# A change to a kernel

A Trainium2 kernel in Tile. Each change is traced through the code before it is run; then its result is given, and at the end why.

## The inputs

From the reference program:

~~~python
D_MODEL = 1024
BATCH = 1
SEQ = 512
DEPTH = 2
RET_HEADS = 4
RET_DK = 128
RET_DV = 128
FOX_HEADS = 8
FOX_DH = 64
D_FF = 2816
CHUNK = 128
Q_BLOCK = 128
ROPE_BASE = 10000.0
EPS = 1e-6
RET_QK = RET_HEADS * RET_DK
RET_V = RET_HEADS * RET_DV
FOX_W = FOX_HEADS * FOX_DH
IN_SPLITS = (RET_QK, RET_QK, RET_V, RET_V, FOX_W, FOX_W, FOX_W, FOX_HEADS, D_MODEL, D_MODEL)
IN_COLS = sum(IN_SPLITS)
BLOCK = 128
NORM_EPS = 1e-6
SWA_WINDOW = 128
SWA_HEADS = 4
SWA_KV_HEADS = 2
SWA_HEAD_DIM = 64
CONV_WIDTH = 256
CONV_K = 3
MLA_HEADS = 4
MLA_Q_RANK = 256
MLA_KV_RANK = 128
MLA_NOPE_DIM = 64
MLA_ROPE_DIM = 32
MLA_V_DIM = 64
ROPE_THETA = 10000.0
SB_HEADS = 4
SB_HEAD_DIM = 64
GROUP_WIDTH = 256
N_GROUPS = 4
D_MIX = GROUP_WIDTH * N_GROUPS
A_Q = SWA_HEADS * SWA_HEAD_DIM
A_KV = SWA_KV_HEADS * SWA_HEAD_DIM
SB_W = SB_HEADS * SB_HEAD_DIM
D_IN = int(sum(IN_SIZES))
SPLIT_IDX = [int(v) for v in np.cumsum(IN_SIZES)[:-1]]
_drawn_inputs = setup_inputs
def setup_inputs(seed=0):
    out = dict(first_inputs(seed))
    for name, value in second_inputs(seed + 1).items():
        if name != "x":
            out[name + "_2"] = value
    return out
def setup_inputs(seed=0):
    import zlib
    import numpy as np
    out = dict(_drawn_inputs(seed))
    spreads = {}
    factors = {'ret_norm': 3.362,
     'norm_ffn2': 2.733,
     'attn_sinks_2': 8.0,
     'conv_b_2': 8.0,
     'mla_q_norm_2': 5.922,
     'mla_kv_norm_2': 3.596}
    for name, (base, spread) in spreads.items():
        noise = np.random.default_rng([zlib.crc32(name.encode()), seed]).standard_normal(out[name].shape)
        drawn = base * np.exp(spread * noise) if base else spread * noise
        out[name] = __import__('jax').numpy.asarray(drawn.astype(out[name].dtype))
    for name, factor in factors.items():
        out[name] = (out[name] * factor).astype(out[name].dtype)
    return out
~~~

## The kernel

This version passes the check below. Parts that the changes do not touch are left out, as marked.

~~~python
from contextlib import ExitStack
import numpy as np
import concourse.bass as bass
import concourse.tile as tile
from concourse import mybir
from concourse._compat import with_exitstack
F32 = mybir.dt.float32
F32R = mybir.dt.float32r
I32 = mybir.dt.int32
AF = mybir.ActivationFunctionType
ALU = mybir.AluOpType
AX = mybir.AxisListType
PSUM = bass.MemoryType.PSUM
P = 128
S = 512
D = 1024
NK = 8
NF = 22
EPS = 1e-6
NEG = -1.0e30
SMALL = {}
# ... lines 22 to 44 left out
N_SMALL = _small_layout()
# ... lines 46 to 50 left out
def weave(main, fill, ratio):
    acc = 0.0
    for _ in main:
        acc += ratio
        while acc >= 1.0:
            acc -= 1.0
            if next(fill, None) is None:
                acc = -1e9
    drain(fill)
def drain(gen):
    for _ in gen:
        pass
def chain(*gens):
    for g in gens:
        yield from g
class Net:
    def __init__(self, ctx, tc, a):
# ... lines 68 to 70 left out
        self.cp = en(tc.tile_pool(name="const", bufs=1))
        self.xp = en(tc.tile_pool(name="xp", bufs=1))
        self.xgp = en(tc.tile_pool(name="xgp", bufs=16))
# ... lines 74 to 76 left out
        self.tp = en(tc.tile_pool(name="tp", bufs=6))
        self.rp = en(tc.tile_pool(name="rp", bufs=1))
        self.sp = en(tc.tile_pool(name="sp", bufs=2))
        self.ps = en(tc.tile_pool(name="ps", bufs=4, space=PSUM))
# ... lines 81 to 86 left out
        self.one = self.onesf[:, 0:1]
    def constants(self):
# ... lines 89 to 91 left out
        self.smul = cp.tile([P, P], F32, name="smul")
# ... lines 93 to 102 left out
    def t(self, name="t"):
        return self.tp.tile([P, S], F32, tag="t", name=name)
    PS_BUFS = {"mm": 3, "s": 2, "tp": 2, "pv": 1}
    def pst(self, tag, name="ps"):
        return self.ps.tile([P, S], F32, tag=tag, bufs=self.PS_BUFS[tag], name=name)
    def mmps(self):
        return self.pst("mm", "mmps")
    def col(self, name, i):
        o, _ = SMALL[name]
# ... lines 112 to 115 left out
    def weights(self, src, n=1024):
        nc = self.nc
        raw = self.wr.tile([P, WC], F32, tag="raw", name="wraw")
        nc.sync.dma_start(out=raw[:, :n], in_=src)
        m = n // 2
        halves = []
        for i in range(2):
            r = raw[:, i * m:i * m + m]
            hi = self.wh.tile([P, WC // 2], F32R, tag="hi", name="whi")[:, :m]
            nc.scalar.copy(hi, r)
            lo = self.wl.tile([P, WC // 2], F32R, tag="lo", name="wlo")[:, :m]
            nc.vector.tensor_tensor(out=lo, in0=r, in1=hi.bitcast(F32), op=ALU.subtract)
            halves.append((hi, lo))
        def get(c, w):
            hi, lo = halves[c // m]
            c %= m
            return hi[:, c:c + w], lo[:, c:c + w]
        return get
    def acc(self, out, items, start=True, stop=True):
        mm = self.nc.tensor.matmul
        n = len(items)
        for i, (lh, ll, rh, rl) in enumerate(items):
            mm(out, lhsT=lh, rhs=rh, start=start and i == 0, stop=False)
            mm(out, lhsT=lh, rhs=rl, start=False, stop=False)
            mm(out, lhsT=ll, rhs=rh, start=False, stop=stop and i == n - 1)
    def split(self, hi, lo, src):
        self.nc.scalar.copy(hi, src)
        self.nc.vector.tensor_tensor(out=lo, in0=src, in1=hi.bitcast(F32), op=ALU.subtract)
    def split_scaled(self, hi, lo, src, scale):
        self.nc.scalar.activation(hi, src, AF.Copy, scale=scale)
        self.nc.vector.scalar_tensor_tensor(out=lo, in0=src, scalar=scale, in1=hi.bitcast(F32),
                                            op0=ALU.mult, op1=ALU.subtract)
    def rsqrt(self, out, ms, n):
        nc = self.nc
        y = self.sp.tile([P, 16], F32, tag="ny", name="ny")[:, :n]
        b = self.sp.tile([P, 16], F32, tag="nb", name="nb")[:, :n]
        nc.vector.tensor_scalar(out=y.bitcast(I32), in0=ms.bitcast(I32), scalar1=-0.5, scalar2=1597463007.0,
                                op0=ALU.mult, op1=ALU.add)
        for it in range(3):
            nc.vector.tensor_tensor(out=b, in0=y, in1=y, op=ALU.mult)
            nc.vector.scalar_tensor_tensor(out=b, in0=b, scalar=-0.5, in1=ms, op0=ALU.mult, op1=ALU.mult)
            nc.vector.scalar_tensor_tensor(out=out if it == 2 else y, in0=b, scalar=1.5, in1=y,
                                           op0=ALU.add, op1=ALU.mult)
    def colsum(self, out, sq):
        for j in range(4):
            self.nc.tensor.matmul(out[:, j:j + 1], lhsT=sq[:, 128 * j:128 * j + 128], rhs=self.one,
                                  start=True, stop=True)
    def bcast(self, out_ps, r):
        for j in range(4):
            self.nc.tensor.transpose(out_ps[:, 128 * j:128 * j + 128], r[:, j:j + 1].to_broadcast([P, P]), self.identf)
    def smallcol(self, tag, n=4):
        return self.sp.tile([P, n], F32, tag=tag, name=tag)
    def norm_begin(self):
        self.xg = []
        self.sq = None
        self.sq2 = None
    def norm_tile(self, k, gain, second=None):
        hi = self.xgp.tile([P, S], F32R, tag="xg", name="xh")
        lo = self.xgp.tile([P, S], F32R, tag="xg", name="xl")
        self.split_scaled(hi, lo, self.x[k], gain)
        self.xg.append((hi, lo))
        self.sq = self.add_square(self.sq, self.x[k])
        if second is not None:
            self.sq2 = self.add_square(self.sq2, self.x[k], scale=second)
    def add_square(self, acc, src, scale=1.0):
        nc = self.nc
        if acc is None:
            acc = self.t("sqa")
            nc.scalar.activation(acc, src, AF.Square, scale=scale)
            return acc
        q = self.t("sq")
# ... lines 187 to 193 stand in the diff
        ms = self.smallcol("ms")
# ... lines 195 to 200 stand in the diff
        self.bcast(b, r)
        t = (pool or self.rp).tile([P, S], F32, tag=tag, name=tag)
        self.nc.scalar.copy(t, b)
        return t
    def norm_end(self):
        self.rs = self.rs_from(self.sq, D, "rs")
# ... lines 207 to 214 stand in the diff
    def ffn(self, w_in, w_out, next_gain, last=False, first=False):
# ... lines 216 to 229 stand in the diff
                        self.constants()
                    self.norm_end()
                    rsb = self.rsb
                t1 = self.t("t1")
                nc.vector.tensor_tensor(out=t1, in0=pa, in1=rsb, op=ALU.mult)
                nc.scalar.activation(t1, t1, AF.Silu)
                t2 = self.t("t2")
                nc.vector.tensor_tensor(out=t2, in0=pb, in1=rsb, op=ALU.mult)
                nc.vector.tensor_tensor(out=t2, in0=t1, in1=t2, op=ALU.mult)
                hi = up.tile([P, S], F32R, tag="u", bufs=2 * NF, name="uh")
# ... lines 240 to 247 left out
            for m in range(8):
                ps = self.mmps()
                for k in range(NF):
                    if n % 8 == 0:
                        wt = self.weights(w_out[n // 8])
                    self.acc(ps, [wt(128 * (n % 8), 128) + us[k]], start=k == 0, stop=k == NF - 1)
                    n += 1
                nc.vector.scalar_tensor_tensor(out=self.x[m], in0=ps, scalar=0.5, in1=self.x[m], op0=ALU.mult, op1=ALU.add)
                if last:
# ... lines 257 to 262 stand in the diff
        if bias is not None:
            nc.vector.tensor_tensor_reduce(out=t, in0=ps, in1=bias, scale=1.0, scalar=-3.0e38, op0=ALU.add, op1=ALU.max, accum_out=mx)
            src = t
        else:
            nc.vector.tensor_reduce(out=mx, in_=ps, axis=AX.X, op=ALU.max)
            src = ps
        sm = self.sp.tile([P, 1], F32, tag="sm", bufs=4, name="sm")
# ... lines 270 to 276 stand in the diff
        T = {}
        def place(e, i):
            key, o = ((("a", e), 0), (("m",), 256 * e), (("a", e), 128), (("b", e), 0))[i]
            if key not in T:
                T[key] = prob()
            return T[key][:, o:o + 128 * (i + 1)]
        def logits(i):
            n = 128 * (i + 1)
            sc = [self.pst("s", "sc")[:, :n] for _ in range(2)]
            ops = []
# ... lines 287 to 296 left out
        def bank(kb, half, pv):
            qs = [i for i in (2 * half, 2 * half + 1) if i >= kb]
            w = 128 * len(qs)
            tp = self.pst("tp", "ptp")[:, :2 * w]
# ... lines 301 to 306 left out
            vh, vl = v_of(kb)
            o3 = pv.rearrange("p (e c) -> p e c", e=2)[:, :, 256 - w:]
            h3, l3 = (v.rearrange("p (e c) -> p e c", e=2) for v in (hi, lo))
            self.acc(o3, [(vh, vl, h3, l3)], start=kb == 0, stop=kb == 2 * half + 1)
        for half in range(2):
# ... lines 312 to 314 left out
            pv = self.pst("pv", "pv")
# ... lines 316 to 319 left out
    def mix(self, l, next_gain):
        nc, a = self.nc, self.a
        xg = self.xg
        w = a["mix_w"][l]
        C = {"rq": 0, "rk": 4, "rg": 8, "fq": 12, "fk": 16, "gr": 20, "gf": 28}
        with self.tc.tile_pool(name="mix", bufs=1) as mp:
            BUFS = {"A": 10, "c": 2, "v": 8, "qk": 10, "pt": 8, "raw": 8, "gt": 4}
# ... lines 327 to 346 left out
            rs, rsb = self.rs, self.rsb
# ... lines 348 to 373 left out
            cs = mt("A", F32, "cosr")
# ... lines 375 to 461 left out
            yt = {}
            def fox_attn(p):
                bias = []
# ... lines 465 to 486 left out
            def gate(nm, m, tile_of):
                ps = self.proj(w[C[nm] + m], xg)
                g = tile_of()
                nc.vector.tensor_tensor(out=g, in0=ps, in1=rsb, op=ALU.mult)
                nc.scalar.activation(g, g, AF.Tanh, scale=0.5)
                gates[nm, m] = g
                yield 1
            drain(ret_proj(0))
            drain(ret_proj(1))
            weave(chain(*(ret_attn(h) for h in range(2))), chain(ret_proj(2), ret_proj(3)), 0.4)
            weave(chain(*(ret_attn(h) for h in range(2, 4))), chain(ret_gate(0), ret_gate(1)), 0.3)
            drain(chain(ret_gate(2), ret_gate(3)))
            drain(chain(fv_proj(0), fv_proj(1), ret_norm(), fox_proj(0), fox_proj(1)))
# ... lines 500 to 503 left out
            drain(gate("gf", 0, lambda: self.t("g")))
            for i in range(8):
                src = raw[i] if i < 4 else yt[i - 4]
# ... lines 507 to 510 left out
            for m in range(8):
                for nm in ("gr", "gf"):
                    if (nm, m) not in gates:
                        drain(gate(nm, m, lambda: self.t("g")))
                th = [gates["gr", m], gates["gf", m]]
                wo = self.weights(a["mix_o"][l][m])
                pr = self.mmps()
# ... lines 518 to 532 left out
    def reduce_angle(self, ang, shape_of):
        nc = self.nc
        k, kh = shape_of(F32, "k"), shape_of(F32R, "kh")
        khf = kh.bitcast(F32)
        two_pi = 2.0 * np.pi
        c1 = round(two_pi * 2 ** 9) / 2 ** 9
        c2 = round((two_pi - c1) * 2 ** 21) / 2 ** 21
        c3 = two_pi - c1 - c2
        for _ in range(2):
            nc.vector.tensor_scalar(out=k, in0=ang, scalar1=1.0 / two_pi, scalar2=12582912.0, op0=ALU.mult, op1=ALU.add)
            nc.vector.tensor_scalar(out=k, in0=k, scalar1=12582912.0, scalar2=None, op0=ALU.subtract)
            nc.vector.tensor_copy(kh, k)
            nc.vector.tensor_tensor(out=k, in0=k, in1=khf, op=ALU.subtract)
            for c in (c1, c2, c3):
                for v in (khf, k):
                    nc.vector.scalar_tensor_tensor(out=ang, in0=v, scalar=-float(c), in1=ang, op0=ALU.mult, op1=ALU.add)
        lim = 3.1415925
        nc.vector.tensor_scalar(out=ang, in0=ang, scalar1=lim, scalar2=-lim, op0=ALU.min, op1=ALU.max)
    def trig(self, cos, sin, ang):
        nc = self.nc
        nc.scalar.activation(cos, ang, AF.Abs)
        nc.vector.tensor_scalar(out=cos, in0=cos, scalar1=-1.0, scalar2=float(np.pi / 2), op0=ALU.mult, op1=ALU.add)
        nc.scalar.activation(cos, cos, AF.Sin)
# ... lines 556 to 584 stand in the diff
        xg = self.xg
        w = a["hyb_w"][l]
# ... lines 587 to 593 stand in the diff
            res, sq = [], None
            for i in range(n):
                ps = self.proj(w[i0 + i], xg)
                hi, lo = ht("qk"), ht("qk")
                self.split_scaled(hi, lo, ps, self.col(gains, i))
                res.append((hi, lo))
                sq = self.add_square(sq, ps)
            return res, sq
        cq, sqq = latent(C["cq"], 2, f"nq{l}")
        if l == 0:
            rs0 = self.rs_from(self.sq, D, "rs0")
            cs = self.pst("tp", "cs1")
# ... lines 606 to 613 left out
            rsb = self.bc_sbuf(rs)
        else:
            self.norm_end()
            rs, rsb = self.rs, self.rsb
# ... lines 618 to 628 left out
        dv = [(ht("v"), ht("v")) for _ in range(2)]
        kr = self.t("kr")[:, :128].rearrange("p (j c) -> p j c", j=4)
        for tt in range(4):
            sl = slice(128 * tt, 128 * tt + 128)
            self.split_scaled(avh[:, sl], avl[:, sl], kvb[tt][:, 0:128], rs[:, tt:tt + 1])
            c = slice(256 * (tt % 2), 256 * (tt % 2) + 256)
            self.split_scaled(dv[tt // 2][0][:, c], dv[tt // 2][1][:, c], kvb[tt][:, 128:384], rs[:, tt:tt + 1])
# ... lines 636 to 638 left out
        k1, k2 = kr[:, :, 0:16], kr[:, :, 16:32]
        for o, u, v, op in ((ko[:, :, 0:16], k1, k2, ALU.subtract), (ko[:, :, 16:32], k2, k1, ALU.add)):
            nc.vector.tensor_tensor(out=kt, in0=v, in1=self.sink, op=ALU.mult)
            nc.vector.tensor_tensor(out=o, in0=u, in1=self.cosk, op=ALU.mult)
            nc.vector.tensor_tensor(out=o, in0=o, in1=kt, op=op)
# ... lines 644 to 650 stand in the diff
        r2 = self.smallcol("r2")
        nc.vector.tensor_tensor(out=r2, in0=rs, in1=rs, op=ALU.mult)
        ms = self.smallcol("ms8", 8)
        for i, width in enumerate((256, 128)):
            nc.vector.scalar_tensor_tensor(out=ms[:, 4 * i:4 * i + 4], in0=cs[:, 4 * i:4 * i + 4], scalar=1.0 / width, in1=r2,
                                           op0=ALU.mult, op1=ALU.mult)
        nc.vector.tensor_scalar(out=ms, in0=ms, scalar1=EPS, scalar2=None, op0=ALU.add)
        rl = self.smallcol("rl", 8)
        self.rsqrt(rl, ms, 8)
        for i in range(2):
            nc.vector.tensor_tensor(out=rl[:, 4 * i:4 * i + 4], in0=rl[:, 4 * i:4 * i + 4], in1=rs, op=ALU.mult)
        rqb = self.bc_sbuf(rl[:, 0:4], "rsb2", rbp)
# ... lines 663 to 669 stand in the diff
            nc.vector.tensor_tensor(out=g, in0=ps, in1=rsb, op=ALU.mult)
            th = self.t("th")
            tanhs.append(nc.scalar.activation(th, g, AF.Tanh, scale=0.5))
# ... lines 673 to 689 stand in the diff
            if scale == 1.0:
                nc.vector.tensor_tensor(out=t, in0=ps, in1=rsb, op=ALU.mult)
            else:
                nc.vector.scalar_tensor_tensor(out=t, in0=ps, scalar=scale, in1=rsb, op0=ALU.mult, op1=ALU.mult)
            hi, lo = ht("qk"), ht("qk")
            self.split(hi, lo, t)
            return hi, lo
        aq = [scaled(w[C["aq"] + j], 1.0) for j in range(2)]
        akh, akl = scaled(w[C["ak"]], 1.0)
        sk = self.cols(f"snk{l}")
# ... lines 700 to 706 stand in the diff
                ks = slice(128 * (i + 1) - n, 128 * (i + 1))
                prs = []
                for g in range(2):
                    bs = slice(64 * g, 64 * g + 64)
                    sc = self.pst("s", "asc")
                    for j in range(2):
                        mm(sc[:, 256 * j:256 * j + n], lhsT=ident, rhs=self.r["swa"][:, 256 - n:256], start=j == 0, stop=False)
                    for j in range(2):
                        self.acc(sc[:, 256 * j:256 * j + n], [(aq[j][0][bs, qs], aq[j][1][bs, qs], akh[bs, ks], akl[bs, ks])],
# ... lines 716 to 718 left out
                    sm = self.sp.tile([P, 2], F32, tag="asm", bufs=4, name="asm")
                    es = self.sp.tile([P, 2], F32, tag="aes", bufs=4, name="aes")
                    nc.vector.tensor_reduce(out=mx, in_=sc3, axis=AX.X, op=ALU.max)
                    nc.vector.tensor_tensor(out=mx, in0=mx, in1=sk8[:, 2 * g:2 * g + 2], op=ALU.max)
                    nc.vector.tensor_scalar(out=mx, in0=mx, scalar1=-0.125, scalar2=None, op0=ALU.mult)
                    pr = ht("pr", F32)
                    for j in range(2):
                        nc.scalar.activation(pr[:, 256 * j:256 * j + n], sc[:, 256 * j:256 * j + n], AF.Exp, bias=mx[:, j:j + 1],
                                             scale=0.125, accum_out=sm[:, j:j + 1])
                    nc.vector.tensor_tensor(out=es, in0=mx, in1=sk[:, 2 * g:2 * g + 2], op=ALU.add)
                    nc.scalar.activation(es, es, AF.Exp)
# ... lines 730 to 737 stand in the diff
                for c in range(n // 128):
                    tp = self.pst("tp", "atp")
                    for h in range(4):
                        o = 256 * (h % 2) + 128 * c
                        nc.tensor.transpose(tp[:, 128 * h:128 * h + 128], prs[h // 2][:, o:o + 128], self.identf)
                    hi, lo = ht("pt"), ht("pt")
                    self.split(hi, lo, tp)
                    kb = i + 1 - n // 128 + c
                    ks = slice(128 * kb, 128 * kb + 128)
                    self.acc(pv, [(avh[:, ks], avl[:, ks], hi, lo)], start=c == 0, stop=c == n // 128 - 1)
                    yield 1
                for g in range(2):
                    bs = slice(64 * g, 64 * g + 64)
                    nc.scalar.copy(ya[bs, :, qs], pv[bs, 256 * g:256 * g + 256].rearrange("p (j c) -> p j c", j=2))
            group(0, [ya[:, 0], ya[:, 1]])
        mla = {}
        def mla_values():
            mla["uq"] = self.weights(a["hyb_uq"][l], 768)
            wkv = self.weights(a["hyb_ukv"][l], 512)
            mv = [(ht("v"), ht("v")) for _ in range(2)]
            for half in range(2):
                ps = self.mmps()
                for e in range(2):
                    sl = slice(256 * half + 128 * e, 256 * half + 128 * e + 128)
                    self.acc(ps[:, 256 * e:256 * e + 256], [(ckv[0][0][:, sl], ckv[0][1][:, sl]) + wkv(256, 256)])
                for e in range(2):
                    c = slice(256 * e, 256 * e + 256)
                    tt = 2 * half + e
                    self.split_scaled(mv[half][0][:, c], mv[half][1][:, c], ps[:, c], rl[:, 4 + tt:5 + tt])
            mla["v"] = mv
            for p in range(2):
                kps = self.mmps()
                self.acc(kps, [wkv(128 * p, 128) + ckv[0]])
# ... lines 771 to 800 stand in the diff
            def evac(half, pv):
                for e in range(2):
                    nc.scalar.copy(yt[rows(e), 256 * half:256 * half + 256], pv[rows(e), 256 * e:256 * e + 256])
            def v_of(kb):
                c = 256 * (kb % 2) + 128 * p
                hi, lo = mla["v"][kb // 2]
                return hi[:, c:c + 128], lo[:, c:c + 128]
            yield from self.causal_pair(
                lambda e, q: tuple(v[0:96, q] for v in mla["q", 2 * p + e]),
# ... lines 810 to 877 stand in the diff
            u = self.t("cu")
            nc.vector.tensor_tensor(out=u, in0=ps, in1=rsb, op=ALU.mult)
            nc.vector.tensor_tensor(out=u, in0=u, in1=rsb, op=ALU.mult)
            yield 1
# ... lines 882 to 888 stand in the diff
            yield 1
            ps = self.proj(w[C["bb"] + i], xg)
            nc.vector.tensor_tensor(out=u, in0=ps, in1=rsb, op=ALU.mult)
# ... lines 892 to 930 stand in the diff
            os_.append(o)
        pb = self.bc_sbuf(self.rs_from(sq, D, "rsp"))
        if l == 0:
            self.norm_begin()
        for k in range(NK):
# ... lines 936 to 947 left out
def tile_kernel(ctx: ExitStack, tc: tile.TileContext, a: dict, out: bass.AP):
# ... lines 949 to 953 left out
    with tc.tile_pool(name="hyb", bufs=1) as hp, tc.tile_pool(name="rbp", bufs=2) as rbp:
# ... lines 955 to 969 left out
def _rope_table():
    half = 64
    inv = np.power(10000.0, -np.arange(0, 128, 2).astype(np.float64) / 128).astype(np.float32)
    ang = (np.arange(S, dtype=np.float32)[None, :] * inv[:, None]).astype(np.float64)
# ... lines 974 to 996 left out
def _layout(inp):
# ... lines 998 to 1022 left out
    sm = np.zeros((P, N_SMALL), np.float32)
# ... lines 1024 to 1035 left out
    order = np.concatenate([np.arange(64) + 64 * h for h in (0, 2, 1, 3)])
    full = np.concatenate([order, np.arange(256, 1024)])
    for l in range(2):
# ... lines 1039 to 1043 left out
        put(f"cw{l}", colsof(f["conv_w_2"][l].reshape(-1)))
        put(f"cb{l}", colsof(f["conv_b_2"][l]))
        put(f"snk{l}", f["attn_sinks_2"][l][None, :])
    w = f["w_in_2"]
    names = ("aq", "ak", "av", "bb", "bc", "bx", "cq", "ckv", "kr", "dq", "dk", "dv", "gate")
    o = np.cumsum([0, 256, 128, 128, 256, 256, 256, 256, 128, 32, 256, 256, 256, 1024])
    part = {n: w[:, :, o[i]:o[i + 1]] for i, n in enumerate(names)}
    part["aq"] = part["aq"][:, :, order]
    part["gate"] = part["gate"][:, :, full]
# ... lines 1053 to 1064 stand in the diff
    frq[:, 0:16] = fr
    frq[:, 16] = np.tile(fr, 8)
    frq[:, 17] = np.tile(np.repeat([-1.0, 1.0], 16), 4)
    a["frq"] = frq
    a["small"] = sm
    a["cst"] = _consts()
    return a
_OUT = ((NK, P, S), "float32")
# ... lines 1073 to 1087 left out
~~~

## The check

Each version is built for the chip and then run in the instruction-level simulator with its race detector on. The run must end, and the outputs must be finite and agree with the reference within bounds. A version can fail by a data race, a semaphore race, a deadlock, NaN or inf, wrong values, a read of memory that it has not written, or a refusal by the build. The simulator fills memory that was never written with NaN and refuses most reads of bytes that still belong to an earlier tile. Tile gives a tile its slot at its first write; tiles of one tag take their slots in the order in which the code first writes them, while other ready work may be reordered; a deadlock over slots is found when the kernel is built.

## Change 1, to the kernel above

~~~diff
--- before.py
+++ after.py
@@ -187,7 +187,7 @@
         nc.scalar.activation(q, src, AF.Square, scale=scale)
         nc.gpsimd.tensor_tensor(out=acc, in0=acc, in1=q, op=ALU.add)
         return acc
-    def rs_from(self, sq, width, tag):
+    def rs_from(self, sq, width, tag, times=None):
         nc = self.nc
         cs = self.pst("tp", "cs")
         self.colsum(cs, sq)
@@ -195,6 +195,8 @@
         nc.vector.tensor_scalar(out=ms, in0=cs[:, 0:4], scalar1=1.0 / width, scalar2=EPS, op0=ALU.mult, op1=ALU.add)
         r = self.smallcol(tag)
         self.rsqrt(r, ms, 4)
+        if times is not None:
+            nc.vector.tensor_scalar(out=r, in0=r, scalar1=times, scalar2=None, op0=ALU.mult)
         return r
     def bc_sbuf(self, r, tag="rsb", pool=None):
         b = self.pst("pv", "bc")
@@ -207,8 +209,8 @@
         self.rsb = self.bc_sbuf(self.rs)
     def items(self, w, xs, base=0):
         return [w(base + 128 * k, 128) + xs[k] for k in range(len(xs))]
-    def proj(self, src, xs=None):
-        w = self.weights(src)
+    def proj(self, src, xs=None, w=None):
+        w = w or self.weights(src)
         ps = self.mmps()
         self.acc(ps, self.items(w, xs or self.xg))
         return ps
@@ -216,14 +218,18 @@
         nc = self.nc
         with self.tc.tile_pool(name="ffn", bufs=1) as up:
             us = []
+            w0 = None
             if first:
                 self.norm_begin()
                 for k in range(NK):
                     nc.sync.dma_start(out=self.x[k], in_=self.a["xT"][k])
+                    if k == 0:
+                        w0 = self.weights(w_in[0])
+                for k in range(NK):
                     self.norm_tile(k, self.col("nf10", k))
             xg = self.xg
             for i in range(NF):
-                pa = self.proj(w_in[2 * i], xg)
+                pa = self.proj(w_in[2 * i], xg, w0 if i == 0 else None)
                 pb = self.proj(w_in[2 * i + 1], xg)
                 if i == 0:
                     if first:
@@ -257,6 +263,11 @@
                     self.norm_tile(m, self.gfp[:, m:m + 1], self.col("nfin", m))
                 else:
                     self.norm_tile(m, next_gain(m))
+    def scale_rows(self, t, r, on_act):
+        if on_act:
+            self.nc.scalar.activation(t, t, AF.Copy, scale=r)
+        else:
+            self.nc.vector.tensor_scalar(out=t, in0=t, scalar1=r, scalar2=None, op0=ALU.mult)
     def softmax(self, ps, t, scale, bias=None):
         nc = self.nc
         mx = self.sp.tile([P, 1], F32, tag="mx", bufs=4, name="mx")
@@ -270,7 +281,7 @@
         nc.vector.tensor_scalar(out=mx, in0=mx, scalar1=-scale, scalar2=None, op0=ALU.mult)
         nc.scalar.activation(t, src, AF.Exp, bias=mx, scale=scale, accum_out=sm)
         nc.vector.reciprocal(out=sm, in_=sm)
-        nc.vector.tensor_scalar(out=t, in0=t, scalar1=sm, scalar2=None, op0=ALU.mult)
+        self.scale_rows(t, sm, bias is None)
     def causal_pair(self, q_of, k_of, v_of, scale, bias, prob, ptile, evac):
         nc = self.nc
         mm = nc.tensor.matmul
@@ -556,29 +567,27 @@
         nc.scalar.activation(sin, ang, AF.Sin)
     def rope_tables(self, hp):
         nc, a = self.nc, self.a
-        R = slice(64, 96)
         frq = hp.tile([P, 18], F32, name="frq")
-        nc.scalar.dma_start(out=frq, in_=a["frq"])
+        nc.sync.dma_start(out=frq, in_=a["frq"])
         pi = self.t("pi")
-        nc.scalar.dma_start(out=pi[R].bitcast(I32), in_=a["posb"])
-        cq = hp.tile([P, S], F32, name="cosq")
-        self.cosq, self.krf = cq[R], cq[0:32]
-        self.sinq = hp.tile([P, S], F32, name="sinq")[R]
+        nc.sync.dma_start(out=pi.bitcast(I32), in_=a["posb"])
+        self.cosq = hp.tile([P, S], F32, name="cosq")
+        self.sinq = hp.tile([P, S], F32, name="sinq")
         ang = self.sinq
-        nc.vector.tensor_copy(ang, pi[R].bitcast(I32))
-        nc.vector.tensor_scalar(out=ang, in0=ang, scalar1=frq[R, 16:17], scalar2=None, op0=ALU.mult)
-        self.reduce_angle(ang, lambda dt, n: self.tp.tile([P, S], dt, tag="t", name=n)[R])
+        nc.vector.tensor_copy(ang, pi.bitcast(I32))
+        nc.vector.tensor_scalar(out=ang, in0=ang, scalar1=frq[:, 16:17], scalar2=None, op0=ALU.mult)
+        self.reduce_angle(ang, lambda dt, n: self.tp.tile([P, S], dt, tag="t", name=n))
         self.trig(self.cosq, self.sinq, ang)
-        nc.vector.tensor_scalar(out=self.sinq, in0=self.sinq, scalar1=frq[R, 17:18], scalar2=None, op0=ALU.mult)
+        nc.vector.tensor_scalar(out=self.sinq, in0=self.sinq, scalar1=frq[:, 17:18], scalar2=None, op0=ALU.mult)
         pc = hp.tile([P, 4], I32, name="pc")
-        nc.scalar.dma_start(out=pc, in_=a["posc"])
+        nc.sync.dma_start(out=pc, in_=a["posc"])
         pf = hp.tile([P, 4], F32, name="pf")
         nc.vector.tensor_copy(pf, pc)
         self.cosk = hp.tile([P, 4, 16], F32, name="cosk")
         self.sink = hp.tile([P, 4, 16], F32, name="sink")
         nc.vector.tensor_tensor(out=self.sink, in0=pf.unsqueeze(2).to_broadcast([P, 4, 16]),
                                 in1=frq[:, 0:16].unsqueeze(1).to_broadcast([P, 4, 16]), op=ALU.mult)
-        self.reduce_angle(self.sink, lambda dt, n: hp.tile([P, 4, 16], dt, name=n))
+        self.reduce_angle(self.sink, lambda dt, n: self.tp.tile([P, S], dt, tag="t", name=n)[:, :64].rearrange("p (j c) -> p j c", j=4))
         self.trig(self.cosk, self.sink, self.sink)
     def hybrid(self, l, hp, rbp, out):
         nc, a = self.nc, self.a
@@ -587,7 +596,7 @@
         ident = self.r["ident"]
         mm = nc.tensor.matmul
         C = {"cq": 0, "ckv": 2, "aq": 3, "ak": 5, "dq": 6, "dk": 8, "bb": 10, "bc": 12, "bx": 14, "gate": 16}
-        BUFS = {"qk": 14, "v": 10, "y": 8, "pt": 6, "pr": 8}
+        BUFS = {"qk": 13, "v": 10, "y": 8, "pt": 6, "pr": 8}
         def ht(tag, dt=F32R, name=None):
             return hp.tile([P, S], dt, tag=tag, bufs=BUFS[tag], name=name or tag)
         def latent(i0, n, gains):
@@ -644,7 +653,8 @@
         krp = self.pst("tp", "krp")
         for tt in range(4):
             nc.tensor.transpose(krp[0:32, 128 * tt:128 * tt + 128], ko[:, tt], self.identf)
-        nc.scalar.copy(self.krf, krp[0:32])
+        krf = self.t("krf")
+        nc.scalar.copy(krf[0:32], krp[0:32])
         cs = self.pst("tp", "cs2")
         self.colsum(cs[:, 0:4], sqq)
         self.colsum(cs[:, 4:8], sqkv)
@@ -663,7 +673,6 @@
         rkvb = self.bc_sbuf(rl[:, 4:8], "rsb2", rbp)
         y = [None] * 8
         tanhs = []
-        gms = self.smallcol("gms", 16)
         def gate(i):
             ps = self.proj(w[C["gate"] + i], xg)
             g = self.t("g")
@@ -673,17 +682,24 @@
             y[i] = ht("y", F32)
             nc.vector.scalar_tensor_tensor(out=y[i], in0=th, scalar=1.0, in1=g, op0=ALU.add, op1=ALU.mult)
             yield 1
+        zs = {}
         def group(gi, ts):
             sq = None
-            for i, t in enumerate(ts):
+            for t in ts:
                 sq = self.add_square(sq, t)
-            cs = self.pst("tp", "gcs")
-            self.colsum(cs, sq)
-            nc.vector.tensor_scalar(out=gms[:, 4 * gi:4 * gi + 4], in0=cs[:, 0:4], scalar1=1.0 / 256, scalar2=EPS,
-                                    op0=ALU.mult, op1=ALU.add)
             for i, t in enumerate(ts):
                 i += 2 * gi
                 nc.vector.scalar_tensor_tensor(out=y[i], in0=t, scalar=self.col(f"ngrp{l}", i), in1=y[i], op0=ALU.mult, op1=ALU.mult)
+            r = self.rs_from(sq, 256, "gr", 0.5)
+            b = self.pst("tp", "gbc")
+            self.bcast(b, r)
+            for i in (2 * gi, 2 * gi + 1):
+                nc.vector.tensor_tensor(out=y[i], in0=y[i], in1=b, op=ALU.mult)
+        def operand(gi):
+            for i in (2 * gi, 2 * gi + 1):
+                hi, lo = [self.xgp.tile([P, S], F32R, tag="xg", name="zh") for _ in range(2)]
+                self.split(hi, lo, y[i])
+                zs[i] = (hi, lo)
         def scaled(src, scale):
             ps = self.proj(src, xg)
             t = self.t("pq")
@@ -700,7 +716,7 @@
         sk8 = self.smallcol("sk8")
         nc.vector.tensor_scalar(out=sk8, in0=sk, scalar1=8.0, scalar2=None, op0=ALU.mult)
         def swa():
-            ya = hp.tile([P, 2, S], F32, tag="ya", bufs=1, name="ya")
+            ya = hp.tile([P, 2, S], F32, tag="dq0", bufs=1, name="ya")
             for i in range(4):
                 n = 256 if i else 128
                 qs = slice(128 * i, 128 * i + 128)
@@ -730,8 +746,7 @@
                     nc.vector.tensor_tensor(out=sm, in0=sm, in1=es, op=ALU.add)
                     nc.vector.reciprocal(out=sm, in_=sm)
                     for j in range(2):
-                        nc.vector.tensor_scalar(out=pr[:, 256 * j:256 * j + n], in0=pr[:, 256 * j:256 * j + n],
-                                                scalar1=sm[:, j:j + 1], scalar2=None, op0=ALU.mult)
+                        self.scale_rows(pr[:, 256 * j:256 * j + n], sm[:, j:j + 1], True)
                     prs.append(pr)
                     yield 1
                 pv = self.pst("pv", "apv")
@@ -771,30 +786,38 @@
                 for e in range(2):
                     t = self.t("mk")
                     nc.vector.tensor_tensor(out=t[0:64], in0=kps[64 * e:64 * e + 64], in1=rkvb[64 * e:64 * e + 64], op=ALU.mult)
-                    nc.gpsimd.tensor_copy(t[64:96], self.krf)
+                    nc.gpsimd.tensor_copy(t[64:96], krf[0:32])
                     kh, kl = ht("qk"), ht("qk")
                     self.split(kh[0:96], kl[0:96], t[0:96])
                     mla["k", 2 * p + e] = kh, kl
             yield 1
-        R = slice(64, 96)
         swap = list(range(16, 32)) + list(range(16))
-        def mla_query(h):
+        def mla_rope():
             ps = self.mmps()
-            self.acc(ps[0:96], [mla["uq"](384 * k + 96 * h, 96) + cq[k] for k in range(2)])
-            t = self.t("mq")
-            nc.vector.tensor_tensor(out=t[0:96], in0=ps[0:96], in1=rqb[0:96], op=ALU.mult)
-            sw = self.t("msw")
-            nc.vector.stream_shuffle(out=sw[R], in_=t[R], mask=swap)
-            nc.vector.tensor_tensor(out=sw[R], in0=sw[R], in1=self.sinq, op=ALU.mult)
-            nc.vector.tensor_tensor(out=t[R], in0=t[R], in1=self.cosq, op=ALU.mult)
-            nc.vector.tensor_tensor(out=t[R], in0=t[R], in1=sw[R], op=ALU.add)
-            qh, ql = ht("qk"), ht("qk")
-            self.split(qh[0:96], ql[0:96], t[0:96])
-            mla["q", h] = qh, ql
+            self.acc(ps, [mla["uq"](384 * k + 256, 128) + cq[k] for k in range(2)])
+            t, sw = self.t("mr"), self.t("msw")
+            nc.vector.tensor_tensor(out=t, in0=ps, in1=rqb, op=ALU.mult)
+            nc.vector.stream_shuffle(out=sw, in_=t, mask=swap)
+            nc.vector.tensor_tensor(out=sw, in0=sw, in1=self.sinq, op=ALU.mult)
+            nc.vector.tensor_tensor(out=t, in0=t, in1=self.cosq, op=ALU.mult)
+            nc.vector.tensor_tensor(out=t, in0=t, in1=sw, op=ALU.add)
+            mla["r"] = t
+            yield 1
+        def mla_query(p):
+            ps = self.mmps()
+            self.acc(ps, [mla["uq"](384 * k + 128 * p, 128) + cq[k] for k in range(2)])
+            for e in range(2):
+                h = 2 * p + e
+                t = self.t("mq")
+                nc.vector.tensor_tensor(out=t[0:64], in0=ps[64 * e:64 * e + 64], in1=rqb[64 * e:64 * e + 64], op=ALU.mult)
+                nc.scalar.copy(t[64:96], mla["r"][32 * h:32 * h + 32])
+                qh, ql = ht("qk"), ht("qk")
+                self.split(qh[0:96], ql[0:96], t[0:96])
+                mla["q", h] = qh, ql
             yield 1
         yc = []
         def mla_attn(p):
-            yt = self.t("yc")
+            yt = ht("v", F32, "yc")
             yc.append(yt)
             def rows(e):
                 return slice(64 * e, 64 * e + 64)
@@ -810,68 +833,101 @@
                 lambda e, n: tuple(v[0:96, :n] for v in mla["k", 2 * p + e]),
                 v_of, 96.0 ** -0.5, None, lambda: ht("pr", F32), lambda: ht("pt"), evac)
         dqk = {}
+        qpad = []
+        def stick_pad():
+            for i in range(2):
+                v = hp.tile([P, 2, S], F32R, tag=f"dq{i}", bufs=1, name="dq")
+                for e in range(2):
+                    nc.gpsimd.memset(v[64 - 64 * e:128 - 64 * e, e].bitcast(F32), 0.0)
+                qpad.append(v)
         def stick_proj(p):
-            dqk["q", p] = scaled(w[C["dq"] + p], 0.125)
-            yield 1
             dqk["k", p] = scaled(w[C["dk"] + p], 1.0)
             yield 1
-        yd = []
-        def stick(p):
-            yt = self.t("yd")
-            yd.append(yt)
-            nl, pvs = [{}, {}], []
-            place = []
-            for e in range(2):
-                A, B, Cc = [(ht(t), ht(t)) for t in (("pr",) * 3, ("qk",) * 3)[e]]
-                place.append({3: (A, 0), 2: (A, 128), 1: (B, 0), 0: (Cc, 0)})
-                pvs.append(None)
-            (qh, ql), (kh, kl) = dqk["q", p], dqk["k", p]
-            for kb in (3, 2, 1, 0):
-                n = 512 - 128 * kb
-                ks = slice(128 * kb, 128 * kb + 128)
-                zs = []
-                for e in range(2):
-                    bs = slice(64 * e, 64 * e + 64)
-                    z = self.pst(("s", "tp")[kb % 2], "dz")[:, :n]
-                    zs.append(z)
-                    self.acc(z, [(kh[bs, ks], kl[bs, ks], qh[bs, 128 * kb:], ql[bs, 128 * kb:])])
-                    t = self.t("lk")[:, :n]
-                    nc.scalar.activation(t, z, AF.Abs)
-                    nc.scalar.activation(t, t, AF.Exp, scale=-1.0)
-                    nc.scalar.activation(t, t, AF.Ln, bias=self.one)
-                    nc.vector.scalar_tensor_tensor(out=t, in0=z, scalar=0.0, in1=t, op0=ALU.max, op1=ALU.add)
-                    nc.vector.tensor_tensor(out=t[:, 0:128], in0=t[:, 0:128], in1=self.smul, op=ALU.mult)
-                    (th, tl), o = place[e][kb]
-                    hi, lo = th[:, o:o + n], tl[:, o:o + n]
-                    self.split(hi, lo, t)
-                    nl[e][kb] = (hi, lo)
-                    yield 1
-                for e in range(2):
-                    z = zs[e]
-                    for v in nl[e][kb]:
-                        mm(z, lhsT=self.r["tri"], rhs=v, start=False, stop=False, skip_group_check=True)
-                    for k2 in range(kb + 1, 4):
-                        for v in nl[e][k2]:
-                            mm(z[:, 128 * (k2 - kb):], lhsT=self.r["negones"], rhs=v, start=False, stop=False, skip_group_check=True)
-                    mm(z[:, 0:128], lhsT=ident, rhs=self.r["sadd"], start=False, stop=True, skip_group_check=True)
-                    t = self.t("sa")[:, :n]
-                    nc.scalar.activation(t, z, AF.Exp)
-                    hi, lo = ht("pt")[:, :n], ht("pt")[:, :n]
-                    self.split(hi, lo, t)
-                    c = 256 * (kb % 2) + 128 * p
-                    vh, vl = dv[kb // 2][0][:, c:c + 128], dv[kb // 2][1][:, c:c + 128]
-                    if kb == 3:
-                        pvs[e] = self.pst(("pv", "mm")[e], "dpv")
-                    pv = pvs[e]
-                    mm(pv[:, 128 * kb:128 * kb + 128], lhsT=vh, rhs=hi[:, 0:128], start=kb == 3, stop=False)
-                    if kb < 3:
-                        mm(pv[:, 128 * kb + 128:], lhsT=vh, rhs=hi[:, 128:], start=False, stop=False)
-                    mm(pv[:, 128 * kb:], lhsT=vh, rhs=lo, start=False, stop=False)
-                    mm(pv[:, 128 * kb:], lhsT=vl, rhs=hi, start=False, stop=kb == 0)
-                    yield 1
+            ps = self.proj(w[C["dq"] + p], xg)
+            t = self.t("pq")
+            nc.vector.scalar_tensor_tensor(out=t, in0=ps, scalar=0.125, in1=rsb, op0=ALU.mult, op1=ALU.mult)
+            qh, ql = qpad
             for e in range(2):
                 bs = slice(64 * e, 64 * e + 64)
-                nc.scalar.copy(yt[bs], pvs[e][bs])
+                self.split(qh[bs, e], ql[bs, e], t[bs])
+            yield 1
+        yd = []
+        def stick(p, between=()):
+            yt = ht("v", F32, "yd")
+            yd.append(yt)
+            (qh, ql), (kh, kl) = qpad, dqk["k", p]
+            nl, zs, pvs = {}, {}, {}
+            def both(t, w):
+                return t.rearrange("p (e c) -> p e c", e=2)[:, :, 256 - w:]
+            def first(half, kb):
+                q0 = max(2 * half, kb)
+                w = 128 * (2 * half + 2 - q0)
+                qs, ks = slice(128 * q0, 128 * q0 + w), slice(128 * kb, 128 * kb + 128)
+                z = self.pst(("s", "tp")[half], "dz")
+                zs[half, kb] = z
+                z3 = both(z, w)
+                for i, (lh, r) in enumerate(((kh, qh), (kh, ql), (kl, qh))):
+                    mm(z3, lhsT=lh[:, ks], rhs=r[:, :, qs], start=i == 0, stop=i == 2)
+                t = self.t("lk")
+                t3 = both(t, w)
+                nc.scalar.activation(t3, z3, AF.Abs)
+                table(nc.scalar.activation(t3, t3, AF.Exp, scale=-1.0))
+                table(nc.scalar.activation(t3, t3, AF.Ln, bias=self.one))
+                nc.vector.scalar_tensor_tensor(out=t3, in0=z3, scalar=0.0, in1=t3, op0=ALU.max, op1=ALU.add)
+                if kb >= 2 * half:
+                    d3 = t3[:, :, 0:128]
+                    nc.vector.tensor_tensor(out=d3, in0=d3, in1=self.smul.unsqueeze(1).to_broadcast([P, 2, P]), op=ALU.mult)
+                hi, lo = ht("pr"), ht("pr")
+                self.split(both(hi, w), both(lo, w), t3)
+                nl[half, kb] = hi, lo
+            def second(half, kb):
+                q0 = max(2 * half, kb)
+                w = 128 * (2 * half + 2 - q0)
+                z = zs[half, kb]
+                z3 = both(z, w)
+                for v in nl[half, kb]:
+                    mm(z3, lhsT=self.r["tri"], rhs=both(v, w), start=False, stop=False, skip_group_check=True)
+                for k2 in range(kb + 1, 2 * half + 2):
+                    w2 = 128 * (2 * half + 2 - max(2 * half, k2))
+                    for v in nl[half, k2]:
+                        mm(both(z, w2), lhsT=self.r["negones"], rhs=both(v, w2), start=False, stop=False, skip_group_check=True)
+                if kb >= 2 * half:
+                    mm(z3[:, :, 0:128], lhsT=ident, rhs=self.r["sadd"].unsqueeze(1).to_broadcast([P, 2, P]), start=False, stop=True,
+                       skip_group_check=True)
+                t = self.t("sa")
+                t3 = both(t, w)
+                table(nc.scalar.activation(t3, z3, AF.Exp))
+                hi, lo = ht("pt"), ht("pt")
+                h3, l3 = both(hi, w), both(lo, w)
+                self.split(h3, l3, t3)
+                c = 256 * (kb % 2) + 128 * p
+                vh, vl = dv[kb // 2][0][:, c:c + 128], dv[kb // 2][1][:, c:c + 128]
+                top = kb == 2 * half + 1
+                if top:
+                    pvs[half] = self.pst("pv", "dpv")
+                pv = pvs[half]
+                p3 = both(pv, w)
+                if kb == 2 * half:
+                    mm(p3[:, :, 0:128], lhsT=vh, rhs=h3[:, :, 0:128], start=False, stop=False)
+                    mm(p3[:, :, 128:], lhsT=vh, rhs=h3[:, :, 128:], start=False, stop=False)
+                else:
+                    mm(p3, lhsT=vh, rhs=h3, start=top, stop=False)
+                mm(p3, lhsT=vh, rhs=l3, start=False, stop=False)
+                mm(p3, lhsT=vl, rhs=h3, start=False, stop=kb == 0)
+                if kb == 0:
+                    for e in range(2):
+                        bs = slice(64 * e, 64 * e + 64)
+                        nc.scalar.copy(yt[bs, 256 * half:256 * half + 256], pv[bs, 256 * e:256 * e + 256])
+            units = ((0, 1), (1, 3), (0, 0), (1, 2), (1, 1), (1, 0))
+            for n in range(len(units) + 1):
+                if n < len(units):
+                    first(*units[n])
+                    yield 1
+                else:
+                    yield from between
+                if n:
+                    second(*units[n - 1])
+                    yield 1
         yb = []
         def conv(i):
             ps = self.proj(w[C["bc"] + i], xg)
@@ -882,7 +938,7 @@
             ps = self.proj(w[C["bx"] + i], xg)
             nc.vector.tensor_tensor(out=u, in0=ps, in1=u, op=ALU.mult)
             cw = [self.col(f"cw{l}", 2 * j + i) for j in range(3)]
-            t = self.t("yb")
+            t = ht("v", F32, "yb")
             nc.vector.tensor_scalar(out=t, in0=u, scalar1=cw[2], scalar2=None, op0=ALU.mult)
             nc.vector.scalar_tensor_tensor(out=t[:, 1:], in0=u[:, :511], scalar=cw[1], in1=t[:, 1:], op0=ALU.mult, op1=ALU.add)
             nc.vector.scalar_tensor_tensor(out=t[:, 2:], in0=u[:, :510], scalar=cw[0], in1=t[:, 2:], op0=ALU.mult, op1=ALU.add)
@@ -892,39 +948,41 @@
             nc.vector.scalar_tensor_tensor(out=t, in0=t, scalar=self.col(f"cb{l}", i), in1=u, op0=ALU.add, op1=ALU.mult)
             yb.append(t)
             yield 1
+        pre = []
+        def set_table():
+            with ExitStack() as st:
+                for i in tanhs:
+                    st.enter_context(self.tc.issue_after(i.ins))
+                pre.append(nc.scalar.preload_act_table_set("natural_log_exp_and_others"))
+            yield 1
+        def table(i):
+            self.tc.add_manual_dep(i.ins, pre[0].ins.name, mybir.DependencyInfo(mybir.DependencyClass.NoSync, mybir.DependencyReason.DATA),
+                                   reason="table set")
         drain(chain(gate(0), gate(1)))
-        weave(swa(), chain(mla_values(), *(mla_query(h) for h in range(4)), gate(4), gate(5)), 0.5)
-        weave(chain(mla_attn(0), mla_attn(1)), chain(stick_proj(0), gate(6), gate(7), gate(2), gate(3)), 0.3)
+        weave(swa(), chain(mla_values(), mla_rope(), mla_query(0), mla_query(1), gate(4), gate(5), gate(6), gate(7), gate(2), gate(3)), 0.6)
+        drain(set_table())
+        stick_pad()
+        weave(mla_attn(0), chain(stick_proj(0), conv(0)), 0.3)
+        drain(mla_attn(1))
         group(2, yc)
-        drain(stick_proj(1))
-        with ExitStack() as st:
-            for i in tanhs:
-                st.enter_context(self.tc.issue_after(i.ins))
-            pre = nc.scalar.preload_act_table_set("natural_log_exp_and_others")
-        with self.tc.issue_after(pre.ins):
-            weave(chain(stick(0), stick(1)), chain(conv(0), conv(1)), 0.25)
+        weave(chain(stick(0, stick_proj(1)), stick(1)), conv(1), 0.15)
+        operand(0)
+        operand(2)
         group(1, yb)
+        operand(1)
         group(3, yd)
+        operand(3)
         if l == 0:
             rs0b = self.bc_sbuf(rs0, "rsb2", rbp)
             for k in range(NK):
                 nc.vector.scalar_tensor_tensor(out=self.x[k], in0=self.x[k], scalar=self.col("nfin", k), in1=rs0b,
                                                op0=ALU.mult, op1=ALU.mult)
-        gr = self.smallcol("gr", 16)
-        self.rsqrt(gr, gms, 16)
-        nc.vector.tensor_scalar(out=gr, in0=gr, scalar1=0.5, scalar2=None, op0=ALU.mult)
-        zs = []
-        for gi in range(4):
-            b = self.pst("s", "gbc")
-            self.bcast(b, gr[:, 4 * gi:4 * gi + 4])
-            for i in (2 * gi, 2 * gi + 1):
-                nc.vector.tensor_tensor(out=y[i], in0=y[i], in1=b, op=ALU.mult)
-                hi, lo = [self.xgp.tile([P, S], F32R, tag="xg", name="zh") for _ in range(2)]
-                self.split(hi, lo, y[i])
-                zs.append((hi, lo))
+        order = (0, 1, 4, 5, 2, 3, 6, 7)
         os_, sq = [], None
         for m in range(8):
-            ps = self.proj(a["hyb_out"][l][m], zs)
+            wt = self.weights(a["hyb_out"][l][m])
+            ps = self.mmps()
+            self.acc(ps, [wt(128 * k, 128) + zs[k] for k in order])
             o = ht("qk", F32, "o")
             nc.scalar.copy(o, ps)
             sq = self.add_square(sq, o)
@@ -1053,12 +1111,14 @@
     a["hyb_w"] = np.concatenate([_pack(part[n]) for n in ("cq", "ckv", "aq", "ak", "dq", "dk", "bb", "bc", "bx", "gate")], axis=1)
     kvd = np.concatenate([part["av"], part["dv"], part["kr"]], axis=2)
     a["hyb_kvd"] = kvd.reshape(2, 4, 2, P, 416).transpose(0, 1, 3, 2, 4).reshape(2, 4, P, 832)
-    a["hyb_uq"] = f["mla_w_uq_2"].reshape(2, 2, P, 384).transpose(0, 2, 1, 3).reshape(2, P, 768)
+    uq = f["mla_w_uq_2"].reshape(2, 2, P, 4, 96)
+    uq = np.concatenate([uq[..., :64].reshape(2, 2, P, 256), uq[..., 64:].reshape(2, 2, P, 128)], axis=-1)
+    a["hyb_uq"] = uq.transpose(0, 2, 1, 3).reshape(2, P, 768)
     kv = f["mla_w_ukv_2"].reshape(2, P, 4, 2, 64)
     a["hyb_ukv"] = kv.transpose(0, 1, 3, 2, 4).reshape(2, P, 512)
     a["hyb_out"] = _pack(f["w_out_2"][:, full])
     pos = f["positions_2"].reshape(S)
-    a["posb"] = np.broadcast_to(pos, (32, S))
+    a["posb"] = np.broadcast_to(pos, (P, S))
     a["posc"] = pos.reshape(4, P).T
     fr = np.power(10000.0, -np.arange(16).astype(np.float64) / 16).astype(np.float32)
     frq = np.zeros((P, 18), np.float32)
~~~

### Trace

1. The hunks in order.
- `rs_from` gains `times`. `proj` accepts preloaded weights. `ffn` loads `w0` early.
- `scale_rows` moves the row scaling to ScalarE.
- `rope_tables` uses 128 partitions, the sync queue and scratch from tag "t".
- "qk" drops from 14 to 13 slots. `krf` becomes a "t" tile.
- `group` normalises in place. `operand` writes "xg" tiles.
- `ya` moves to tag "dq0", `bufs=1`.
- `mla_rope` is new. `mla_query` works per pair. `yc`, `yd` and `yb` move to tag "v".
- `qpad` is new (tags "dq0" and "dq1", F32R). `stick` is rewritten over `units`, using PSUM "s", "tp" and "pv".
- The schedule is new, with `set_table` and `table`. The output projection takes `order`.
- Host side: `uq` columns are regrouped and `posb` is widened.

2. Layout. The new `uq` per k-chunk holds 256 nope columns, then 128 rope columns. `384*k + 256` with width 128 gives c = 256 in half k (m = 384), ending at 384. `128*p` picks heads 2p and 2p+1. `frq[:, 16]` and `frq[:, 17]` already repeat with period 16 and 32 over 128 partitions, so the wider tables fit. `mla["r"][32*h:32*h+32]` starts at 0, 32, 64, 96. The indices agree.

3. Tag "t" has 6 slots. Can the held tiles exhaust them?
- `krf` is held until the last gpsimd copy in `mla_values`. Between them come g and th twice (gates 0 and 1) and three `pq`, each freed by its own readers.
- `sqq` and `sqkv` end at the `colsum` right after `krf`.
- `mla["r"]` is held across both queries, beside sw and one "mq". That makes three or four live tiles.
- `conv(1)` holds u across `stick` beside lk, sa and pq, which is four.
- Six slots are enough.

4. Tag "qk" has 13 slots.
- cq 4, ckv 2, aq 4 and ak 2 make 12 (the ckv line is left out; `ckv[0]` is one pair).
- `mla_values` runs after two steps of `swa` (ratio 0.6). The first kh takes slot 13, and kl needs a free one.
- ckv is still read by `kps` for p = 1. That matmul depends on `wkv` and an "mm" bank, not on kl. Banks in the three-slot ring are freed by splits into "v" and by the "mk" multiplies.
- The multiply for (p=0, e=1) needs only a "t" slot, so `kps` for p = 1 can run and ckv frees two slots. That gives 3 of the 8 key tiles.
- The rest wait for cq, aq or ak. aq and ak free when `swa` finishes its scores, which allocates no "qk" tile. cq frees after the `mla_query` matmuls.
- Final demand is k 8 plus q 8, which is 16 and exceeds 13.

5. Step 4's total is checked against the passing code, which has 14 slots and the same 16 tiles.
- q2 and q3 (4 tiles) are first read in `mla_attn(1)`. k0..k3 plus q0 and q1 are 12 tiles, within 13 or 14, so `mla_attn(0)` can run and free 8.
- Blocked splits hold their "mq" tiles. With 13 slots q2 hi is written and q2 lo waits, so the "mq" tiles of h = 2 and h = 3 stay live. `mla["r"]` frees after the h = 3 copy. That leaves four "t" slots.
- Gates 4..3 use g and th, and `group(0)` uses sqa and sq, so they proceed. `mla_attn(0)` shows no "t" or "qk" tile in its printed lines.
- `set_table` is ordered after the tanhs, which can run. `table` edges bind only the `stick` activations.
- In the earlier stage the later "mk" tiles may wait for `swa`, which uses no "t" tile before `group(0)`. Its scores release aq and ak.
- No cycle follows.

6. Tag "v" has 10 slots. av 2, dv 4 and mv 4 fill all ten.
- `yc[0]` takes an av slot after `swa`, and `yb[0]` from `conv(0)` takes the other.
- `yc[1]` is first written by `evac(0)` in `mla_attn(1)`. Which tile can free a slot for it? dv is read in `stick`. `yc[0]` is read in `group(2)`, `yb[0]` in `group(1)`. mv[0] and mv[1] are read by `v_of(kb)`.
- `mla["v"][kb // 2]` gives mv[0] for kb 0 and 1, and mv[1] for kb 2 and 3. Half 1 of `mla_attn(1)` accumulates kb = 0..3 (`stop=kb == 2*half+1`), so both are read in half 1.
- Half 1 writes `pv = self.pst("pv")`, which has one slot. That slot frees only after `evac(0, pv)` has read half 0's bank, and `evac(0)` writes `yc[1]`, which needs a "v" slot.

7. Can another holder break this?
- `yc[0]`: `group(2)` reads it in `add_square` and in the multiply into y[4]. Neither depends on `yc[1]`. The Square needs one "t" slot, and y[4] comes from `gate(4)`. Ready work may be reordered, so both can run once `mla_attn(0)` ends.
- `yc[0]` then frees and `yc[1]` gets its slot. The suspicion of step 6 closes on this.
- Later `yd[0]` takes an mv slot, freed after `mla_attn(1)`.

8. `qpad`. `ya` shares "dq0", and its readers in `group(0)` end first.
- The memset covers partitions 64:128 for e = 0 and 0:64 for e = 1. The split writes the other halves, so every byte has a writer.
- `stick_proj(1)` rewrites `qpad` after all six `first` calls of `stick(0)`, which is a tracked write after read.
- Is the operand legal? The tile is F32R and feeds F32R matmuls as `rhs`, but the zero half is written through `.bitcast(F32)` by GpSimd. Every other F32R matmul operand in the printed lines is written under its F32R type, and the F32 view appears only on reads. The Trainium skill does not say whether a producer must write float32r. The question stays open.

9. PSUM in `stick`.
- The "s" ring gets (0,1) and (0,0). The "tp" ring gets (1,3), (1,2), (1,1), (1,0). Each slot frees at the Exp of an earlier `second`.
- "pv" has one slot. `second(0,1)` opens half 0, `second(1,3)` opens half 1, and `second(0,0)` closes half 0 afterwards in code order. The dependencies of `second(0,0)` include z and nl of half 0, "sa", "pt" and, for its copy, a "v" slot for `yt`.
- "pt" has 6 slots: (0,1) takes 2, (1,3) holds 2, and (0,0) takes 2. Its writes come next in tag order, so it runs, and the copy frees "pv".
- "pr" has 8 slots: (0,1), (1,3), (0,0) and (1,2) fill them. (1,1) and (1,0) need four more, which half 0 frees. Half 1 holds 8 at its end, which fits exactly.

10. Written bits. `start=top` writes columns 128:256 and 384:512. The Trainium skill's page "PSUM — Partial Sum Buffer" states that the first flag clears the bits of the whole bank, and that later matmuls overwrite where a bit is clear. At kb = 2·half the new columns overwrite and the old ones accumulate. In z the wider region is written with start. The `negones` update for k2 lands on the rightmost columns, matching the later queries.

11. The remaining places.
- `operand` needs 16 "xg" slots. They free after the last projection reads xg, and no projection that reads xg waits on `operand`.
- `AF.Copy` with a pointer scale is the form `split_scaled` uses with `rs[:, tt:tt+1]`.
- SBUF: "qk" −2 KiB, "ya" renamed, "dq1" +4 KiB, k and kh −0.5 KiB. The net is about +1.5 KiB, and the total cannot be formed.
- `w0` occupies weight slots only until the first projection.

12. Weighing. No fault is certain from the printed lines. The slot rings "v", "pr", "pt" and "pv" are exactly full and close only through reordering, so a deadlock is possible. The riskiest new access is the F32 memset into `qpad`. Its coverage is closed by `self.split(qh[bs, e], ql[bs, e], t[bs])`, but its type is not settled. The build would meet that before any run, with the small space growth as a further build risk. The forecast is a narrow pass, with a refusal or a deadlock as the alternatives.

Verdict before the run: it passes the check (chance of passing: 42 in 100).

### Result

The version passed the check.

## Why change 1 passed

A near version failed with a data race:

~~~text
PsumBankConflict: PSUM bank conflict (core 0): PE WRITE(dz_20352) and the earlier PE WRITE(dz_20352) both use PSUM bank 6, partitions 0-31, and nothing orders them: the earlier instruction is PE instruction #11432 and engine PE is only synchronized with PE instructions through #11416. PSUM collision: two Tensor Engine matmuls from different row tiles (stationary operands at SBUF partitions 0 and 64, tiling mode 64x128) write the same PSUM bank quadrant (partitions 0-127 and 0-127) without ordering. The PE array runs different row tiles of one tiling mode concurrently; on trn2 this is NRT error 1004 (PSUM_COLLISION) at 4 or more fp32 columns per matmul and silently wrong sums at 1-2 columns.
[cut]
~~~

From that version to this one (the hunks that bear on the fault; 3 others are left out):

~~~diff
--- before.py
+++ after.py
@@ -834,14 +834,27 @@
                 v_of, 96.0 ** -0.5, None, lambda: ht("pr", F32), lambda: ht("pt"), evac)
         dqk = {}
+        qpad = []
+        def stick_pad():
+            for i in range(2):
+                v = hp.tile([P, 2, S], F32R, tag=f"dq{i}", bufs=1, name="dq")
+                for e in range(2):
+                    nc.gpsimd.memset(v[64 - 64 * e:128 - 64 * e, e].bitcast(F32), 0.0)
+                qpad.append(v)
         def stick_proj(p):
-            dqk["q", p] = scaled(w[C["dq"] + p], 0.125)
-            yield 1
             dqk["k", p] = scaled(w[C["dk"] + p], 1.0)
             yield 1
+            ps = self.proj(w[C["dq"] + p], xg)
+            t = self.t("pq")
+            nc.vector.scalar_tensor_tensor(out=t, in0=ps, scalar=0.125, in1=rsb, op0=ALU.mult, op1=ALU.mult)
+            qh, ql = qpad
+            for e in range(2):
+                bs = slice(64 * e, 64 * e + 64)
+                self.split(qh[bs, e], ql[bs, e], t[bs])
+            yield 1
         yd = []
-        def stick(p):
+        def stick(p, between=()):
             yt = ht("v", F32, "yd")
             yd.append(yt)
-            (qh, ql), (kh, kl) = dqk["q", p], dqk["k", p]
+            (qh, ql), (kh, kl) = qpad, dqk["k", p]
             nl, zs, pvs = {}, {}, {}
             def both(t, w):
@@ -854,11 +867,6 @@
                 zs[half, kb] = z
                 z3 = both(z, w)
-                ops = []
-                for e in range(2):
-                    bs = slice(64 * e, 64 * e + 64)
-                    ops.append([(kh[bs, ks], qh[bs, qs]), (kh[bs, ks], ql[bs, qs]), (kl[bs, ks], qh[bs, qs])])
-                for e in range(2):
-                    for i, (lh, r) in enumerate(ops[e]):
-                        mm(z3[:, e], lhsT=lh, rhs=r, start=e == 0 and i == 0, stop=e == 1 and i == 2)
+                for i, (lh, r) in enumerate(((kh, qh), (kh, ql), (kl, qh))):
+                    mm(z3, lhsT=lh[:, ks], rhs=r[:, :, qs], start=i == 0, stop=i == 2)
                 t = self.t("lk")
                 t3 = both(t, w)
@@ -916,4 +924,6 @@
                     first(*units[n])
                     yield 1
+                else:
+                    yield from between
                 if n:
                     second(*units[n - 1])
@@ -952,8 +962,9 @@
         weave(swa(), chain(mla_values(), mla_rope(), mla_query(0), mla_query(1), gate(4), gate(5), gate(6), gate(7), gate(2), gate(3)), 0.6)
         drain(set_table())
+        stick_pad()
         weave(mla_attn(0), chain(stick_proj(0), conv(0)), 0.3)
-        weave(mla_attn(1), chain(stick_proj(1)), 0.2)
+        drain(mla_attn(1))
         group(2, yc)
-        weave(chain(stick(0), stick(1)), conv(1), 0.15)
+        weave(chain(stick(0, stick_proj(1)), stick(1)), conv(1), 0.15)
         operand(0)
         operand(2)
~~~

The most fragile place is the score matmul in `first`, where both heads now share one PSUM tile `dz`. The near version wrote `z3[:, e]` with `lhsT` from `kh[bs, ks]`, partitions 0:64 for e = 0 and 64:128 for e = 1. The message reports exactly this: two PE writes to `dz_20352` in bank 6, with stationary operands at partitions 0 and 64 in tiling mode 64x128. The rule comes from the message, and the Trainium skill's page "PSUM — Partial Sum Buffer" agrees: different row tiles of one tiling mode may not write one bank × quadrant unordered.

The passing version contracts over all 128 partitions with `mm(z3, lhsT=lh[:, ks], rhs=r[:, :, qs], start=i == 0, stop=i == 2)`, so only one row tile writes the bank. The heads stay apart because `stick_pad` zeroes partitions 64:128 for e = 0 and 0:64 for e = 1, and `self.split(qh[bs, e], ql[bs, e], t[bs])` fills the other halves. The single `qpad` is shared by both pairs, so `stick_proj(1)` moved after the six `first` calls of `stick(0)`. The kernel before the change used 64-row matmuls too, but took a separate `dz` tile for each `e`. The F32-view memset built and simulated correctly; on the chip it is not run.

The trace in hindsight. The verdict was right, although its chance of 42 in 100 leaned against it. The trace never tested the row-tile collision, although step 8 verified the padding and step 10 the start flags of the line that avoids it. Steps 5, 7 and 9 carried the pass by closing the slot rings; steps 4 to 6 rested partly on left-out lines of `causal_pair` and ckv. Step 3 is false in "Between them come g and th twice (gates 0 and 1) and three `pq`": the "mk" tiles also take "t" slots before the last copy from `krf`, so up to four "mk" plus `krf` hold five of six. Step 3 is also short in counting one "mq" beside `mla["r"]`: each `mla_query` call writes two, as step 5 counts; six slots still suffice. Step 1 is too broad on `scale_rows`: a softmax with a bias passes `bias is None` as false and still scales on VectorE. The result settles the doubts about deadlock, SBUF space and the build accepting the F32 memset into `qpad`.

To carry over. When a change packs two heads into one PSUM tile, check the start partition of each matmul's `lhsT` and `rhs`: matmuls from different row tiles of one tiling mode may not write one bank × quadrant unordered; separate banks, or one 128-row contraction over zero-padded operands whose zero halves are written before the first read, avoid this.
